# A change to a kernel

A Trainium2 kernel in raw Bass. Each change is traced through the code before it is run; then its result is given, and at the end why.

## The inputs

From the reference program:

~~~python
D_MODEL = 1024
BATCH = 1
SEQ = 512
DEPTH = 1
MIX_WIDTH = D_MODEL
ATT_WIDTH = MIX_WIDTH // 2
ATT_HEAD_DIM = 64
ATT_HEADS = ATT_WIDTH // ATT_HEAD_DIM
ROT_DIM = ATT_HEAD_DIM // 4
ROPE_THETA = 500000.0
MOBA_BLOCK = 256
MOBA_TOPK = 3
Q_CHUNK = 128
MLSTM_WIDTH = MIX_WIDTH - ATT_WIDTH
MLSTM_HEADS = 4
MLSTM_HEAD_DIM = MLSTM_WIDTH // MLSTM_HEADS
MLSTM_CHUNK = 64
CONV_WIDTH = 4
NORM_EPS = 1e-6
IN_SPLITS = (ATT_WIDTH,) * 4 + (MLSTM_WIDTH,) * 5 + (MLSTM_HEADS,) * 2
kernel_name = 'hybrid_moba_mlstm_block'
_drawn_inputs = setup_inputs
def setup_inputs(seed: int = 0) -> dict:
    key = jax.random.key(seed)
    ks = jax.random.split(key, 12)
    f32 = jnp.float32
    nrm = lambda k, shape: jax.random.normal(k, shape, f32)
    in_cols = sum(IN_SPLITS)
    return {
        'x': nrm(ks[0], (BATCH, SEQ, D_MODEL)),
        'pre_norm_g': 1.0 + 0.05 * nrm(ks[1], (DEPTH, D_MODEL)),
        'w_in': nrm(ks[2], (DEPTH, D_MODEL, in_cols)) * D_MODEL ** -0.5,
        'mlstm_i_bias': 0.1 * nrm(ks[3], (DEPTH, MLSTM_HEADS)),
        'mlstm_f_bias': jnp.linspace(3.0, 6.0, MLSTM_HEADS, dtype=f32)[None, :] + 0.01 * nrm(ks[4], (DEPTH, MLSTM_HEADS)),
        'conv_w': nrm(ks[5], (DEPTH, CONV_WIDTH, 2 * MLSTM_WIDTH)) * CONV_WIDTH ** -0.5,
        'conv_b': 0.01 * nrm(ks[6], (DEPTH, 2 * MLSTM_WIDTH)),
        'attn_out_g': 1.0 + 0.05 * nrm(ks[7], (DEPTH, ATT_WIDTH)),
        'mlstm_out_g': 1.0 + 0.05 * nrm(ks[8], (DEPTH, MLSTM_WIDTH)),
        'w_out': nrm(ks[9], (DEPTH, MIX_WIDTH, D_MODEL)) * MIX_WIDTH ** -0.5,
        'post_norm_g': 1.0 + 0.05 * nrm(ks[10], (DEPTH, D_MODEL)),
    }
def setup_inputs(seed=0):
    import zlib
    import numpy as np
    out = dict(_drawn_inputs(seed))
    spreads = {}
    factors = {'mlstm_i_bias': 200.0, 'conv_b': 8.0, 'mlstm_out_g': 12.237, 'attn_out_g': 3.435}
    for name, (base, spread) in spreads.items():
        noise = np.random.default_rng([zlib.crc32(name.encode()), seed]).standard_normal(out[name].shape)
        drawn = base * np.exp(spread * noise) if base else spread * noise
        out[name] = jnp.asarray(drawn.astype(out[name].dtype))
    for name, factor in factors.items():
        out[name] = (out[name] * factor).astype(out[name].dtype)
    return out
~~~

## The kernel

This version passes the check below. Parts that the changes do not touch are left out, as marked.

~~~python
from contextlib import ExitStack
import numpy as np
import concourse.bass as bass
from concourse import mybir
F32 = mybir.dt.float32
F32R = mybir.dt.float32r
ALU = mybir.AluOpType
ACT = mybir.ActivationFunctionType
P = 128
SEQ = 512
D = 1024
NT = SEQ // P
NK = D // P
AW = 512
AH, DH = 8, 64
MH, MD = 4, 128
MV = MD + 2
ROT = DH // 4
HALF = ROT // 2
KCONV = 4
EPS = 1e-6
FAR = -1e30
BIG = 3e38
Q_SCALE = DH ** -0.5
K_SCALE = MD ** -0.5
AQ, AK, AV, AZ, MQ, MK, MVC, MO, MZ, MG = (AW * i for i in range(10))
SLOTS = [("in", "cols", k, MVC) for k in range(NK)]
for _h in range(MH):
    for _c in (MQ, MK):
        SLOTS += [("in", "heads", k, _c + _h * MD) for k in (0, 4)]
for _c in (AZ, AK, AV, AQ, MZ, MO):
    SLOTS += [("in", "cols", k, _c) for k in range(NK)]
for _r in (4, 0):
    SLOTS += [("out", "cols", _r + k, c * AW) for c in range(2) for k in range(4)]
S_MV, S_QK, S_AZ, S_AK, S_AV, S_AQ, S_MZ, S_MO, S_OM, S_OA = 0, 8, 24, 32, 40, 48, 56, 64, 72, 80
NSLOT = len(SLOTS)
RAW = 4
RING = 8
AHEAD = 6
X_AFTER = {3: 1, 5: 2, 7: 3}
R_PRE, R_AG, R_MG, R_CB, R_CW, R_END = 0, 8, 12, 16, 24, 56
F_E, F_U, F_ACC, F_PM, F_END = 0, 5120, 6152, 7176, 8200
F_X = 0
F_SC, F_SM, F_P, F_YA, F_XR, F_Y = 0, 1024, 2048, 3072, 4096, 6144
R_QK, R_MV, R_P = 0, 4096, 8256
R_KT, R_V, R_QT, R_PT, R_SIZE = 0, 4096, 8192, 12288, 14336
E_AT = [0, 2048, 3584, 4608]
P_AT = [0, 512, 896, 1152]
NU = NT * AH
U_AZ, U_AK, U_AV, U_AQ, U_MZ, U_MO, U_OM = 12, 16, 20, 24, 28, 32, 36
UNIT_SLOT = {3: S_QK, 15: S_AK, 19: S_AV, 23: S_AQ, 27: S_MZ, 31: S_MO, 35: S_OM, 42: S_OM + 4, 43: S_OA}
UNIT_SLOT.update({4 + n: S_QK + 2 * n + 2 for n in range(2 * MH)})
HEAD_AT = (S_QK + 8, S_QK + 12, S_QK + 17, S_QK + 22)
PE_ST = {HEAD_AT[h] + j: (h, j) for h in range(MH) for j in range(NT)}
PE_PV = {HEAD_AT[h] + NT + q: (h, q) for h in range(MH) for q in range(2)}
LAG_T, LAG_PV = 2, 3
EVENTS = {}
PRIORITY = ("q_T", "z_part", "om", "oa", "cut", "ya", "ya_sq", "ya_ms", "ya_gate", "z", "om_out", "y", "y_ms", "y_fin", "turn")
def _event(step, kind, *what):
    EVENTS.setdefault(step, []).append((kind, what))
_event(0, "q_T", 2)
_event(1, "q_T", 3)
Z_END = [0] + [3 * n - 1 for n in range(1, 2 * NT)]
for _n in range(1, 2 * NT):
    for _k in range(NK):
        _event(Z_END[_n] - 2 + _k // 3, "z_part", _n, _k)
        if _n in (NT - 1, 2 * NT - 1):
            _event(Z_END[_n] - 2 + _k // 3, "cut", (S_MO if _n == NT - 1 else S_OM) + _k)
    _event(Z_END[_n], "z", _n)
OM_START = Z_END[-1] + 1
for _n in range(2 * NT):
    for _k in range(4):
        _event(OM_START + _n, "om", _n, _k)
        if _n // 2 == NT - 1:
            _event(OM_START + _n, "cut", S_OA + 4 * (_n % 2) + _k)
    _event(OM_START + _n, "om_out", _n)
TURNS = [(Z_END[NT + _t] + 1, "ym", _t) for _t in range(NT)]
TURNS += [(OM_START + 1, "ya", 0), (OM_START + 2, "ya", 1), (AH * 3 + LAG_PV + 4, "ya", 2), (AH * 4 + LAG_PV + 2, "ya", 3)]
for _n, _turn in enumerate(TURNS):
    _event(_turn[0], "turn", _n)
OA_STEPS = ((30,) * 4 + (32,) * 4, (35,) * 4 + (36,) * 4, (37,) * 4 + (38,) * 4, (39,) * 8)
for _i, _steps in enumerate(OA_STEPS):
    _s = AH * _i + AH - 1 + LAG_PV
    _late = int(_i < NT - 1)
    _event(_s, "ya", _i)
    _event(_s + _late, "ya_sq", _i)
    _event(_s + 1 + _late, "ya_ms", _i)
    _event(_s + 2 + _late, "ya_gate", _i)
    for _k in range(8):
        _event(_steps[_k], "oa", _i, _k)
        if _k % 4 == 3:
            _event(_steps[_k], "y", _i, _k // 4)
    _event(_steps[-1] + 1, "y_ms", _i)
    _event(_steps[-1] + 2, "y_fin", _i)
STEPS = max(EVENTS) + 1
for _s in EVENTS:
    EVENTS[_s].sort(key=lambda e: PRIORITY.index(e[0]))
def _sharers():
    users, where, last, now = [("z", 0)], {}, {0: ("q", 0), 1: ("q", 1)}, 1
    for s in range(STEPS):
        starts = {"z_part": "z", "om": "om", "oa": "oa"}
        for kind, what in EVENTS.get(s, ()):
            if kind in starts and what[-1] % (NK if kind == "z_part" else 4) == 0:
                users.append((starts[kind], 2 * what[0] + what[1] // 4 if kind == "oa" else what[0]))
        users += [(kind, what[0]) for kind, what in EVENTS.get(s, ()) if kind == "turn"]
    for user in users:
        at = 1 - now
        if user[0] != "turn":
            now = at
        where[user] = (at, last[at])
        last[at] = user
    return where
SHARED = _sharers()
def unit(u):
    return NT - 1 - u // AH, u % AH
def build(nc, x, pre_g, w_in, i_bias, f_bias, conv_w, conv_b, attn_g, mlstm_g, w_out, post_g, rope, out):
    with ExitStack() as ctx:
        def sb(name, shape, dt=F32):
            return ctx.enter_context(nc.sbuf_tensor(name, shape, dt))
        def sem(name):
            return ctx.enter_context(nc.semaphore(name))
        xT_hi = sb("xT_hi", [P, NK, SEQ], F32R)
        xT_lo = sb("xT_lo", [P, NK, SEQ], F32R)
        w_raw = sb("w_raw", [P, RAW, AW])
        w_hi = sb("w_hi", [P, RING, AW], F32R)
        w_lo = sb("w_lo", [P, RING, AW], F32R)
        farena = sb("farena", [P, F_END])
        rarena = sb("rarena", [P, R_SIZE], F32R)
        silu_az = sb("silu_az", [P, NT, AW])
        gy = sb("gy", [P, 2, NT, AW])
        post = sb("post", [P, D])
        tmp = sb("tmp", [P, 2, AW])
        rbc = sb("rbc", [P, SEQ])
        junk = sb("junk", [P, D], mybir.dt.bfloat16)
        ident = sb("ident", [P, P])
        ones = sb("ones", [P, P])
        causal = sb("causal", [P, SEQ])
        causalT = sb("causalT", [P, P])
        rope_sb = sb("rope_sb", [P, NT, 2 * ROT])
        rtmp = sb("rtmp", [P, 2, AH * ROT])
        prow = sb("prow", [R_AG, P])
        prow2 = sb("prow2", [R_END - R_AG, P])
        pcol = sb("pcol", [P, R_END])
        wg_raw = sb("wg_raw", [P, NK, 8])
        wg_hi = sb("wg_hi", [P, NK, 32], F32R)
        wg_lo = sb("wg_lo", [P, NK, 32], F32R)
        bias8 = sb("bias8", [P, 8])
        bias32 = sb("bias32", [P, 32])
        bcol = sb("bcol", [16, 2])
        aT = sb("aT", [P, NT, 16])
        emt = sb("emt", [P, NT, MH])
        ssx = sb("ssx", [P, NT])
        msx = sb("msx", [P, NT])
        rx = sb("rx", [P, NT])
        mhalf = sb("mhalf", [P, NT])
        bns = sb("bns", [P, 2, 6])
        mva = sb("mva", [P, 2, 2])
        den = sb("den", [P, 2])
        iden = sb("iden", [P, 2])
        vs1 = sb("vs1", [P, 2])
        vs2 = sb("vs2", [P, 2])
        vr = sb("vr", [P, 2])
        hsc = sb("hsc", [P, 2])
        mx = sb("mx", [P, NU])
        rsum = sb("rsum", [P, NU])
        rrec = sb("rrec", [P, NU])
# ... lines 167 to 172 left out
        bank = [ctx.enter_context(nc.psum_tensor(f"bank{i}", [P, 512], F32)) for i in range(8)]
        def f_part(at, *shape):
            n = int(np.prod(shape))
            v = farena[:, at:at + n]
            return v if len(shape) == 1 else v.rearrange("p (a b) -> p a b", a=shape[0]) if len(shape) == 2 \
                else v.rearrange("p (a b c) -> p a b c", a=shape[0], b=shape[1])
        def r_part(at, *shape):
            n = int(np.prod(shape))
            v = rarena[:, at:at + n]
            return v if len(shape) == 1 else v.rearrange("p (a b) -> p a b", a=shape[0]) if len(shape) == 2 \
                else v.rearrange("p (a b c) -> p a b c", a=shape[0], b=shape[1])
        x_sb = f_part(F_X, NT, D)
# ... lines 185 to 193 left out
        pm_lo = r_part(R_P + 2560, 2, 1280)
        gate, ym = gy[:, 0], gy[:, 1]
        rows = [gy[0:16, i // 4, i % 4, :] for i in range(8)]
        gate_rows = gy[0:32, 1, 2, :]
# ... lines 198 to 202 left out
        prob = f_part(F_P, 2, SEQ)
        ya = f_part(F_YA, 2, AW)
        xr = f_part(F_XR, 2, D)
        yb = f_part(F_Y, 2, D)
        yg = (tmp[:].rearrange("p a c -> p (a c)"), f_part(F_SM, D))
        kT_hi = r_part(R_KT, 4, SEQ)
        kT_lo = r_part(R_KT + 4 * SEQ, 4, SEQ)
        v_hl = r_part(R_V, NT * AH, 2 * DH)
        qT = r_part(R_QT, 2 * NT, AW)
        pT = r_part(R_PT, 4, SEQ)
        g_dram = nc.dram_tensor("g_rows", (16, SEQ), F32, kind="Internal").ap()
# ... lines 214 to 322 left out
        def projected(eng, p):
            if p in UNIT_SLOT:
                eng.wait_ge(w_used, UNIT_SLOT[p])
            else:
                eng.wait_ge(proj_ps, sum(1 for q in range(p + 1) if q not in UNIT_SLOT))
        def shared(kind, n):
            return bank[SHARED[kind, n][0]]
        def turn_tile(n):
            step, kind, i = TURNS[n]
            return (0, i) if kind == "ym" else (4, NT - 1 - i)
        def store(sp, i):
            t = NT - 1 - i
            for c in range(2):
                cols = slice(c * AW, (c + 1) * AW)
                sp.wait_ge(out_ready, 2 * i + c + 1)
                sp.dma_start(out[0, t * P:(t + 1) * P, cols], xr[:, i % 2, cols]).then_inc(out_done[i], 16)
# ... lines 339 to 341 left out
            def load_x(t):
                sp.dma_start(x_sb[:, t, :], x2[t * P:(t + 1) * P, :]).then_inc(x_in[t], 16)
# ... lines 344 to 380 left out
        def _(g):
            def rows_of(p):
                return p.rearrange("o (c p) -> (o c) p", p=P)
# ... lines 384 to 409 left out
            def rsqrt(dst, src):
                return g.tensor_tensor(dst, src, mhalf[:, 0:src.shape[1]], ALU.pow)
# ... lines 412 to 424 left out
            def pm_low(n):
                h, j = n // NT, n % NT
                w = SEQ - P * j
                g.wait_ge(pm_hi_done, n + 1)
                part = (slice(None), h % 2, slice(P_AT[j], P_AT[j] + w))
                g.tensor_tensor(pm_lo[part], pm[:, n % 2, 0:w], pm_hi[part].bitcast(F32), ALU.subtract)\
                    .then_inc(pm_lo_done, 1)
# ... lines 432 to 437 left out
            def z_gate(n):
                t = n - NT
                g.wait_ge(z_done, n + 1)
                g.tensor_tensor(gate[:, t, :], gate[:, t, :], tmp[:, t % 2, :], ALU.mult).then_inc(gate_mul, 1)
                g.wait_ge(gate_mul, t + 1)
                if t == 0:
                    g.wait_ge(ym_done, 2 * MH)
                g.tensor_tensor(ym[:, t, :], ym[:, t, :], gate[:, t, :], ALU.mult).then_inc(ym_gated, 1)
            for s in range(STEPS):
                for kind, what in EVENTS.get(s, ()):
                    i = what[0]
                    if kind == "z" and i >= NT:
                        z_gate(i)
                    elif kind == "ya_ms":
                        g.wait_ge(msa_done, i + 1)
                        rsqrt(ra[:, i:i + 1], msa[:, i:i + 1]).then_inc(ra_done, 1)
                    elif kind == "y_ms":
                        g.wait_ge(msy_done, i + 1)
                        rsqrt(ry[:, i:i + 1], msy[:, i:i + 1]).then_inc(ry_done, 1)
        def az_evac(a, t):
            projected(a, U_AZ + t)
            a.activation(silu_az[:, t, :], bank[t][:], ACT.Silu, scale=rx[:, t:t + 1]).then_inc(az_done, 1)
        def z_evac(a, n):
            t = n % NT
            projected(a, U_MZ + n)
            if n >= NT + 2:
                a.wait_ge(gate_mul, t - 1)
            a.activation(gate[:, t, :] if n < NT else tmp[:, t % 2, :], shared("z", n)[:],
                         ACT.Silu if n < NT else ACT.Sigmoid, scale=rx[:, t:t + 1]).then_inc(z_done, 1)
        def om_evac(a, n):
            t, c = n // 2, n % 2
            projected(a, U_OM + n)
            a.wait_ge(turn_ps, t + 1)
            a.wait_ge(ym_gated, t + 1)
            a.activation(y_mlstm[:, c, t, :], shared("om", n)[:], ACT.Copy).then_inc(om_done, 1)
        def kt_high(a, t):
            a.wait_ge(kt_ps, t + 1)
            a.activation(kT_hi[:, :, t * P:(t + 1) * P], bank[6 + t % 2][:].rearrange("p (k c) -> p k c", k=4),
                         ACT.Copy).then_inc(kt_hi, 1)
        @block.scalar
        def _(a):
            links = [0]
            def link(ins):
                links[0] += 1
                ins.then_inc(achain, 1)
                a.wait_ge(achain, links[0])
            def cut(n):
                if n >= NSLOT:
                    return
                a.wait_ge(raw_in[n % RAW], 16 * (n // RAW + 1))
                if n >= RING:
                    a.wait_ge(w_used, n - RING + 1)
                a.activation(w_hi[:, n % RING, :], w_raw[:, n % RAW, :], ACT.Copy).then_inc(w_hi_done, 1)
            def x_hi(n):
                t, j = n // 2, n % 2
                a.wait_ge(xt_scaled, n + 1)
                a.activation(xT_hi[:, 4 * j:4 * j + 4, t * P:(t + 1) * P],
                             tmp[:, n % 2, :].rearrange("p (k c) -> p k c", k=4), ACT.Copy).then_inc(xt_hi, 1)
            def x_squares(t):
                if t:
                    a.wait_ge(ssx_done, t)
                a.wait_ge(x_in[t], 16 if t else 32)
                a.activation(junk[:], x_sb[:, t, :], ACT.Square, accum_out=ssx[:, t:t + 1]).then_inc(ssx_done, 1)
            def mv_high(t):
                projected(a, t)
                a.wait_ge(rx_done, 1)
                a.activation(mv_hi[:, t, :, 0:MD], bank[t][:].rearrange("p (h d) -> p h d", h=MH), ACT.Copy,
                             scale=rx[:, t:t + 1]).then_inc(mv_hi_done, 1)
            x_hi(0)
            cut(0)
            x_hi(1)
            for n in range(1, NK):
                cut(n)
            x_hi(2)
            x_hi(3)
# ... lines 513 to 522 left out
            for n in range(RING, RING + 4):
                cut(n)
            a.wait_ge(fgate_ps, 1)
            a.wait_ge(bcol_done, 1)
# ... lines 527 to 532 left out
            def decays(j):
                a.wait_ge(g_masked, j + 1)
                for h in range(MH):
                    a.activation(decay[j][:, h, :], decay[j][:, h, :], ACT.Exp,
                                 bias=aT[:, j, 4 * j + h:4 * j + h + 1]).then_inc(decay_done, 1)
            def conv_silu(n):
                a.wait_ge(conv_done, n + 1)
                a.activation(cacc[:, n % 2, :], cacc[:, n % 2, :], ACT.Silu).then_inc(silu_done, 1)
                a.wait_ge(silu_done, n + 1)
                if n >= 4:
                    a.wait_ge(st_ps, 4 * (n // 2 - 1))
                a.activation(qk_hi[:, n % 4, :], cacc[:, n % 2, :], ACT.Copy).then_inc(qk_hi_done, 1)
            def pm_high(n):
                h, j = n // NT, n % NT
                w = SEQ - P * j
                a.wait_ge(pm_done, n + 1)
                if h >= 2:
                    a.wait_ge(mpv_ps, 2 * (h - 1))
                a.activation(pm_hi[:, h % 2, P_AT[j]:P_AT[j] + w], pm[:, n % 2, 0:w], ACT.Copy).then_inc(pm_hi_done, 1)
            for b in range(S_QK, S_AV):
                if b == S_AK:
                    for t in range(NT):
                        az_evac(a, t)
                if b == S_QK:
                    cut(b + AHEAD - 2)
                    cut(b + AHEAD - 1)
                cut(b + AHEAD)
                if b == S_QK + 6:
                    a.wait_ge(aT_done, 1)
                    a.activation(emt[:], bank[6][:, 0:NT * 32].rearrange("p (t c) -> p t c", t=NT)[:, :, 16:16 + MH],
                                 ACT.Exp).then_inc(emt_done, 1)
                if b in (S_QK + 6, S_QK + 7):
                    for j in range(2):
                        decays(2 * (b - S_QK - 6) + j)
                if b % 2 == 1 and S_QK + 3 <= b < S_QK + 3 + 4 * MH:
                    conv_silu((b - S_QK - 3) // 2)
                if b in PE_ST:
                    h, j = PE_ST[b]
                    pm_high(h * NT + j)
            for b in range(S_AV, S_MZ):
                if b == S_AV:
                    for t in range(NT):
                        projected(a, U_AK + t)
                        a.activation(keys[:, t, :], bank[t][:], ACT.Copy, scale=rx[:, t:t + 1]).then_inc(k_raw, 1)
                if b == S_AQ:
                    for t in range(NT):
                        projected(a, U_AV + t)
                        a.activation(v_hl[:, t * AH:(t + 1) * AH, 0:DH], bank[t][:].rearrange("p (h d) -> p h d", h=AH),
                                     ACT.Copy, scale=rx[:, t:t + 1]).then_inc(v_hi_done, 1)
                cut(b + AHEAD)
                if S_AV + 2 <= b < S_AV + 6:
                    kt_high(a, b - S_AV - 2)
            def q_copy(i):
                t = NT - 1 - i
                projected(a, U_AQ + i)
                a.activation(queries[:, i, :], bank[i][:], ACT.Copy, scale=rx[:, t:t + 1]).then_inc(q_raw, 1)
            def q_high(i):
                a.wait_ge(qt_ps, i + 1)
                a.activation(qT[:, 2 * i, :], bank[4 + i][:], ACT.Copy).then_inc(qt_hi, 1)
            def turn_high(n):
                k, t = turn_tile(n)
                a.wait_ge(turn_scaled, n + 1)
                projected(a, U_MO + t)
                a.activation(xT_hi[:, k:k + 4, t * P:(t + 1) * P], turned[:, n % 2, :].rearrange("p (k c) -> p k c", k=4),
                             ACT.Copy).then_inc(turn_hi, 1)
            squares = {"ya": 0, "y": 0}
            def junk_free():
                a.wait_ge(ssx_done, NT)
                for kind, done in (("ya", ssa_done), ("y", ssy_done)):
                    if squares[kind]:
                        a.wait_ge(done, squares[kind])
            q_copy(0)
            q_copy(1)
            cut(S_MZ + AHEAD)
            q_copy(2)
            cut(S_MZ + AHEAD + 1)
            q_copy(3)
            q_high(0)
            q_high(1)
            z_evac(a, 0)
            for s in range(STEPS):
                if s < NU:
                    n = (unit(s)[0] + 1) * P
                    a.wait_ge(masked, s + 1)
                    if s >= 2:
                        a.wait_ge(pt_ps, s - 1)
                    a.activation(prob[:, s % 2, 0:n], sm[:, s % 2, 0:n], ACT.Exp, scale=-1.0, bias=mx[:, s:s + 1],
                                 accum_out=rsum[:, s:s + 1]).then_inc(prob_done, 1)
                for kind, what in EVENTS.get(s, ()):
                    if kind == "z":
                        z_evac(a, *what)
                    elif kind == "om_out":
                        om_evac(a, *what)
                u = s - LAG_T
                if 0 <= u < NU:
                    n = (unit(u)[0] + 1) * P
                    a.wait_ge(pt_ps, u + 1)
                    if u >= 2:
                        a.wait_ge(pv_ps, u - 1)
                    a.activation(pT[:, 2 * (u % 2), 0:n], bank[4 + u % 2][:, 0:n], ACT.Copy).then_inc(pt_hi, 1)
                for kind, what in EVENTS.get(s, ()):
                    i = what[0]
                    if kind == "q_T":
                        q_high(i)
                    elif kind == "cut":
                        cut(i)
                    elif kind == "turn":
                        turn_high(i)
                    elif kind == "ya_sq":
                        a.wait_ge(ya_done, i + 1)
                        junk_free()
                        squares["ya"] += 1
                        a.activation(junk[:, 0:AW], ya[:, i % 2, :], ACT.Square,
                                     accum_out=ssa[:, i:i + 1]).then_inc(ssa_done, 1)
                    elif kind == "y":
                        i, c = what
                        a.wait_ge(y_done, 2 * i + c + 1)
                        junk_free()
                        squares["y"] += 1
                        a.activation(junk[:, 0:AW], yb[:, i % 2, c * AW:(c + 1) * AW], ACT.Square,
                                     accum_out=ssy[:, 2 * i + c:2 * i + c + 1]).then_inc(ssy_done, 1)
        @block.vector
        def _(v):
            links = [0]
            def link(ins):
                links[0] += 1
                ins.then_inc(vchain, 1)
                v.wait_ge(vchain, links[0])
            def f32(ap):
                return ap.bitcast(F32)
            def cut(n):
                if n >= NSLOT:
                    return
                v.wait_ge(w_hi_done, n + 1)
                v.tensor_tensor(w_lo[:, n % RING, :], w_raw[:, n % RAW, :], f32(w_hi[:, n % RING, :]),
                                ALU.subtract).then_inc(w_lo_done, 1)
            def scaled(dst, src, row):
                return v.tensor_tensor(dst.rearrange("p (k c) -> p k c", k=4), src.rearrange("p (k c) -> p k c", k=4),
                                       pcol[:, row:row + 4].unsqueeze(2).to_broadcast([P, 4, P]), ALU.mult)
            def mv_low(t):
                v.wait_ge(mv_hi_done, t + 1)
                v.wait_ge(mv_ones, 2)
                v.scalar_tensor_tensor(out=mv_lo[:, t, :, 0:MD], in0=bank[t][:].rearrange("p (h d) -> p h d", h=MH),
                                       scalar=rx[:, t:t + 1], in1=f32(mv_hi[:, t, :, 0:MD]), op0=ALU.mult,
                                       op1=ALU.subtract).then_inc(mv_lo_done, 1)
            v.wait_ge(par_ps, 1)
            v.tensor_copy(pcol[:, 0:R_AG], bank[3][:, 0:R_AG]).then_inc(par_done, 1)
            v.wait_ge(par_done, 1)
            def x_scale(n):
                v.wait_ge(xt_ps, n + 1)
                if n >= 2:
                    v.wait_ge(xt_lo, n - 1)
                scaled(tmp[:, n % 2, :], bank[4 + n % 4][:], R_PRE + 4 * (n % 2)).then_inc(xt_scaled, 1)
            def x_low(n):
                t, j = n // 2, n % 2
                part = (slice(None), slice(4 * j, 4 * j + 4), slice(t * P, (t + 1) * P))
                v.wait_ge(xt_hi, n + 1)
                v.tensor_tensor(xT_lo[part], tmp[:, n % 2, :].rearrange("p (k c) -> p k c", k=4), f32(xT_hi[part]),
                                ALU.subtract).then_inc(xt_lo, 1)
            def x_cut(t):
                for n in (2 * t, 2 * t + 1):
                    x_scale(n)
                for n in (2 * t, 2 * t + 1):
                    x_low(n)
            x_scale(0)
            x_scale(1)
            x_low(0)
            for n in range(4):
                cut(n)
            x_low(1)
            for n in range(4, NK):
                cut(n)
            x_cut(1)
            x_cut(2)
            v.wait_ge(wg_in, 16)
            v.wait_ge(bias_in, 32)
            for q in range(2):
                raw = wg_raw[:, :, 4 * q:4 * q + 4].unsqueeze(2).to_broadcast([P, NK, NT, MH])
                hi = wg_hi[:, :, 16 * q:16 * q + 16].rearrange("p k (j h) -> p k j h", j=NT)
                lo = wg_lo[:, :, 16 * q:16 * q + 16].rearrange("p k (j h) -> p k j h", j=NT)
                link(v.tensor_copy(hi, raw))
                v.tensor_tensor(lo, raw, f32(hi), ALU.subtract).then_inc(wg_done, 1)
                v.tensor_copy(bias32[:, 16 * q:16 * q + 16].rearrange("p (j h) -> p j h", j=NT),
                              bias8[:, 4 * q:4 * q + 4].unsqueeze(1).to_broadcast([P, NT, MH])).then_inc(bias32_done, 1)
            x_cut(3)
            v.wait_ge(par2_ps, 1)
            v.tensor_copy(pcol[:, R_AG:], bank[3][:, 0:R_END - R_AG]).then_inc(par_done, 1)
            v.wait_ge(ssx_done, NT)
            v.tensor_scalar(msx[:], ssx[:], 1.0 / D, EPS, ALU.mult, ALU.add).then_inc(msx_done, 1)
            v.wait_ge(rx_done, 1)
            for t in range(NT):
                v.tensor_scalar(rbc[:, t * P:(t + 1) * P], ident[:], rx[:, t:t + 1], None,
                                ALU.mult).then_inc(diag_done, 1)
            for t in range(NT - 1):
                mv_low(t)
            cut(RING)
            cut(RING + 1)
            v.wait_ge(rbc_ps, 1)
            v.tensor_copy(rbc[:], bank[7][:]).then_inc(rbc_done, 1)
# ... lines 732 to 739 left out
            v.wait_ge(bcol_done, 1)
            cut(RING + 2)
            cut(RING + 3)
            v.wait_ge(fgate_ps, 1)
            v.tensor_scalar(rows[6], rows[6], bcol[:, 0:1], None, ALU.add).then_inc(igate_done, 1)
# ... lines 745 to 762 left out
            def conv_in(n):
                u = upad[:, n % 2, :]
                projected(v, 4 + n)
                v.wait_ge(rbc_done, 1)
                if n >= 2:
                    v.wait_ge(conv_done, n - 1)
                v.tensor_tensor(u[:, KCONV - 1:KCONV - 1 + SEQ], bank[n % 4][:], rbc[:], ALU.mult).then_inc(u_done, 1)
# ... lines 770 to 785 left out
            def qk_low(n):
                v.wait_ge(qk_hi_done, n + 1)
                v.tensor_tensor(qk_lo[:, n % 4, :], cacc[:, n % 2, :], f32(qk_hi[:, n % 4, :]),
                                ALU.subtract).then_inc(qk_lo_done, 1)
            def weighted(h, j):
                n = h * NT + j
                w = SEQ - P * j
                v.wait_ge(st_ps, n + 1)
                v.wait_ge(decay_done, MH * NT)
                if n >= 2:
                    v.wait_ge(pm_lo_done, n - 1)
                v.scalar_tensor_tensor(out=pm[:, n % 2, 0:w], in0=bank[4 + n % 2][:, 0:w], scalar=K_SCALE,
                                       in1=decay[j][:, h, :], op0=ALU.mult, op1=ALU.mult).then_inc(pm_done, 1)
# ... lines 799 to 816 left out
            def head_norm(n):
                h, t0 = n // 2, 2 * (n % 2)
                pv = bank[6 + n % 2][:, 0:2 * MV].rearrange("p (t c) -> p t c", t=2)
                v.wait_ge(vr_done, n + 1)
                link(v.tensor_tensor(hsc[:], vr[:], iden[:], ALU.mult))
                for q in range(2):
                    ins = v.tensor_scalar(ym[:, t0 + q, h * MD:(h + 1) * MD], pv[:, q, 0:MD], mva[:, q, 0:1],
                                          hsc[:, q:q + 1], ALU.subtract, ALU.mult)
                ins.then_inc(ym_done, 1)
            for b in range(S_QK, S_AV):
                if b == S_QK:
                    cut(b + AHEAD - 2)
                    cut(b + AHEAD - 1)
                cut(b + AHEAD)
                if b == S_QK + 2:
                    v.wait_ge(gcol_ps, 1)
                    v.tensor_copy(aT[:], bank[6][:, 0:NT * 32].rearrange("p (t c) -> p t c", t=NT)[:, :, 0:16])\
                        .then_inc(aT_done, 1)
                if b % 2 == 1 and b < S_AZ:
                    conv_in((b - S_QK) // 2)
                if b in PE_ST:
                    weighted(*PE_ST[b])
                if b % 2 == 1 and b < S_AZ:
                    conv((b - S_QK) // 2)
                if b % 2 == 0 and S_QK + 4 <= b < S_QK + 4 + 4 * MH:
                    qk_low((b - S_QK - 4) // 2)
                if b - 1 in PE_PV:
                    head_norm(2 * PE_PV[b - 1][0] + PE_PV[b - 1][1])
                if b in PE_PV:
                    head_stats(2 * PE_PV[b][0] + PE_PV[b][1])
            def rope(buf, t):
                xs = buf.rearrange("p (h d) -> p h d", h=AH)
                ra_, rb = (rtmp[:, q, :].rearrange("p (h d) -> p h d", h=AH) for q in range(2))
                def table(at, n):
                    return rope_sb[:, t, at:at + n].unsqueeze(1).to_broadcast([P, AH, n])
                v.tensor_tensor(ra_, xs[:, :, 0:ROT], table(0, ROT), ALU.mult)
                v.tensor_tensor(rb[:, :, 0:HALF], xs[:, :, HALF:ROT], table(ROT, HALF), ALU.mult)
                link(v.tensor_tensor(rb[:, :, HALF:ROT], xs[:, :, 0:HALF], table(ROT + HALF, HALF), ALU.mult))
                return v.tensor_tensor(xs[:, :, 0:ROT], ra_, rb, ALU.add)
            def kt_low(t):
                part = (slice(None), slice(None), slice(t * P, (t + 1) * P))
                v.wait_ge(kt_hi, t + 1)
                v.tensor_tensor(kT_lo[part], bank[6 + t % 2][:].rearrange("p (k c) -> p k c", k=4), f32(kT_hi[part]),
                                ALU.subtract).then_inc(kt_lo, 1)
            v.wait_ge(rope_in, 16)
            for b in range(S_AV, S_MZ):
                if b == S_AQ:
                    for t in range(NT):
                        part = v_hl[:, t * AH:(t + 1) * AH]
                        v.wait_ge(v_hi_done, t + 1)
                        v.scalar_tensor_tensor(out=part[:, :, DH:], in0=bank[t][:].rearrange("p (h d) -> p h d", h=AH),
                                               scalar=rx[:, t:t + 1], in1=f32(part[:, :, 0:DH]), op0=ALU.mult,
                                               op1=ALU.subtract).then_inc(v_lo_done, 1)
                cut(b + AHEAD)
                if S_AV <= b < S_AV + 4:
                    t = b - S_AV
                    v.wait_ge(k_raw, t + 1)
                    if t:
                        v.wait_ge(k_roped, t)
                    rope(keys[:, t, :], t).then_inc(k_roped, 1)
                if S_AV + 2 <= b < S_AV + 6:
                    kt_low(b - S_AV - 2)
            def q_rope(i):
                v.wait_ge(q_raw, i + 1)
                v.wait_ge(k_roped, NT)
                if i:
                    v.wait_ge(q_roped, i)
                rope(queries[:, i, :], NT - 1 - i).then_inc(q_roped, 1)
            def q_low(i):
                v.wait_ge(qt_hi, i + 1)
                v.tensor_tensor(qT[:, 2 * i + 1, :], bank[4 + i][:], f32(qT[:, 2 * i, :]),
                                ALU.subtract).then_inc(qt_lo, 1)
            def turn(n):
                k, t = turn_tile(n)
                part = (slice(None), slice(k, k + 4), slice(t * P, (t + 1) * P))
                v.wait_ge(turn_ps, n + 1)
                if n >= 2:
                    v.wait_ge(turn_lo, n - 1)
                scaled(turned[:, n % 2, :], shared("turn", n)[:], R_MG if TURNS[n][1] == "ym" else R_AG).then_inc(turn_scaled, 1)
                v.wait_ge(turn_hi, n + 1)
                v.tensor_tensor(xT_lo[part], turned[:, n % 2, :].rearrange("p (k c) -> p k c", k=4), f32(xT_hi[part]),
                                ALU.subtract).then_inc(turn_lo, 1)
            q_rope(0)
            q_rope(1)
            cut(S_MZ + AHEAD)
            q_low(0)
            cut(S_MZ + AHEAD + 1)
            q_rope(2)
            q_rope(3)
            q_low(1)
            for s in range(STEPS):
                if s < NU:
                    n = (unit(s)[0] + 1) * P
                    v.wait_ge(score_ps, s + 1)
                    if s >= 2:
                        v.wait_ge(prob_done, s - 1)
                    v.tensor_tensor_reduce(sm[:, s % 2, 0:n], bank[2 + s % 2][:, 0:n], causal[:, SEQ - n:], -Q_SCALE,
                                           BIG, ALU.add, ALU.min, mx[:, s:s + 1]).then_inc(masked, 1)
                u = s - LAG_T
                if 0 <= u < NU:
                    n = (unit(u)[0] + 1) * P
                    v.wait_ge(pt_hi, u + 1)
                    v.tensor_tensor(pT[:, 2 * (u % 2) + 1, 0:n], bank[4 + u % 2][:, 0:n],
                                    f32(pT[:, 2 * (u % 2), 0:n]), ALU.subtract).then_inc(pt_lo, 1)
                for kind, what in EVENTS.get(s, ()):
                    i = what[0]
                    if kind == "q_T":
                        q_low(i)
                    elif kind == "cut":
                        cut(i)
                    elif kind == "turn":
                        turn(i)
                    elif kind == "ya":
                        v.wait_ge(pv_ps, AH * (i + 1))
                        link(v.reciprocal(rrec[:, AH * i:AH * i + AH], rsum[:, AH * i:AH * i + AH]))
                        yv = ya[:, i % 2, :].rearrange("p (h d) -> p h d", h=AH)
                        for q in range(2):
                            link(v.tensor_reduce(yv[:, 4 * q:4 * q + 4, :],
                                                 bank[6 + q][:].rearrange("p (h a d) -> p h d a", h=4, a=2),
                                                 mybir.AxisListType.X, ALU.add))
                        v.tensor_tensor(yv, yv,
                                        rrec[:, AH * i:AH * i + AH].unsqueeze(2).to_broadcast([P, AH, DH]),
                                        ALU.mult).then_inc(ya_done, 1)
                    elif kind == "ya_ms":
                        v.wait_ge(ssa_done, i + 1)
                        v.tensor_scalar(msa[:, i:i + 1], ssa[:, i:i + 1], 1.0 / AW, EPS, ALU.mult, ALU.add)\
                            .then_inc(msa_done, 1)
                    elif kind == "ya_gate":
                        v.wait_ge(ra_done, i + 1)
                        v.scalar_tensor_tensor(out=ya[:, i % 2, :], in0=ya[:, i % 2, :], scalar=ra[:, i:i + 1],
                                               in1=silu_az[:, NT - 1 - i, :], op0=ALU.mult, op1=ALU.mult)\
                            .then_inc(ya_gated, 1)
                    elif kind == "y":
                        i, c = what
                        cols = slice(c * AW, (c + 1) * AW)
                        v.wait_ge(oa_ps, 2 * i + c + 1)
                        v.wait_ge(om_done, 2 * NT)
                        if i >= 2:
                            v.wait_ge(ssy_done, 2 * (i - 1))
                        v.tensor_tensor(yb[:, i % 2, cols], shared("oa", 2 * i + c)[:], y_mlstm[:, c, NT - 1 - i, :],
                                        ALU.add).then_inc(y_done, 1)
                        v.wait_ge(y_done, 2 * i + c + 1)
                        v.wait_ge(post_in, 16)
                        if i == 0:
                            v.wait_ge(gate_mul, NT)
                        elif i == 1:
                            v.wait_ge(prob_done, NU)
                        else:
                            v.wait_ge(out_ready, 2 * (i - 1))
                        v.tensor_tensor(yg[i % 2][:, cols], yb[:, i % 2, cols], post[:, cols],
                                        ALU.mult).then_inc(y_gained, 1)
                    elif kind == "y_ms":
                        v.wait_ge(ssy_done, 2 * i + 2)
                        link(v.tensor_tensor(msy[:, i:i + 1], ssy[:, 2 * i:2 * i + 1], ssy[:, 2 * i + 1:2 * i + 2],
                                             ALU.add))
                        v.tensor_scalar(msy[:, i:i + 1], msy[:, i:i + 1], 1.0 / D, EPS, ALU.mult, ALU.add)\
                            .then_inc(msy_done, 1)
                    elif kind == "y_fin":
                        v.wait_ge(ry_done, i + 1)
                        v.wait_ge(xr_in[i], 16)
                        v.wait_ge(y_gained, 2 * i + 2)
                        for c in range(2):
                            cols = slice(c * AW, (c + 1) * AW)
                            v.scalar_tensor_tensor(out=xr[:, i % 2, cols], in0=yg[i % 2][:, cols],
                                                   scalar=ry[:, i:i + 1], in1=xr[:, i % 2, cols], op0=ALU.mult,
                                                   op1=ALU.add).then_inc(out_ready, 1)
        @block.tensor
        def _(pe):
            def product(o, hi, lo, m_hi, m_lo, start, stop):
                pe.matmul(o, hi, m_hi, start=start, stop=False)
                pe.matmul(o, hi, m_lo, start=False, stop=False)
                return pe.matmul(o, lo, m_hi, start=False, stop=stop)
            def x_part(k, t):
                cols = slice(t * P, (t + 1) * P)
                return xT_hi[:, k, cols], xT_lo[:, k, cols]
            def w_part(n, cols=slice(0, AW)):
                return w_hi[:, n % RING, cols], w_lo[:, n % RING, cols]
            pe.wait_ge(ident_done, 1)
            pe.wait_ge(par_in, 16)
            pe.transpose(bank[3][:, 0:R_AG], prow[:], ident[0:R_AG, 0:R_AG]).then_inc(par_ps, 1)
            def turn_x(t):
                for n in (2 * t, 2 * t + 1):
                    j = n % 2
                    pe.wait_ge(x_in[t], 16 if t else 32)
                    if n >= 4:
                        pe.wait_ge(xt_scaled, n - 3)
                    for k in range(4):
                        mm = pe.transpose(bank[4 + n % 4][:, k * P:(k + 1) * P],
                                          x_sb[:, t, (4 * j + k) * P:(4 * j + k + 1) * P], ident[:])
                    mm.then_inc(xt_ps, 1)
            def mv_part(t, ks):
                for k in ks:
                    pe.wait_ge(xt_lo, 2 * t + 1 + k // 4)
                    pe.wait_ge(w_lo_done, k + 1)
                    mm = product(bank[t][:], *x_part(k, t), *w_part(k), k == 0, k == NK - 1)
                    if t == NT - 1:
                        mm.then_inc(w_used, 1)
                    elif k == NK - 1:
                        mm.then_inc(proj_ps, 1)
            turn_x(0)
# ... lines 1017 to 1048 left out
            def by_slot(n, k, nk, part, free):
                pe.wait_ge(w_lo_done, n + 1)
                for t in range(NT):
                    if k == 0:
                        free(t)
                    mm = product(bank[t][:], *part(k, t), *w_part(n), k == 0, k == nk - 1)
                    if k == nk - 1 and t < NT - 1:
                        mm.then_inc(proj_ps, 1)
                mm.then_inc(w_used, 1)
            def gate_cols():
                pe.wait_ge(grows_done, 1)
                for t in range(NT):
                    pe.transpose(bank[6][:, 32 * t:32 * t + 16], rows[5][:, t * P:(t + 1) * P], ident[0:16, 0:16])
                    mm = pe.transpose(bank[6][:, 32 * t + 16:32 * t + 32], rows[0][:, t * P:(t + 1) * P],
                                      ident[0:16, 0:16])
                mm.then_inc(gcol_ps, 1)
            def head_scores(h, j):
                n, q, kk = h * NT + j, 2 * (h % 2), 2 * (h % 2) + 1
                pe.wait_ge(qk_lo_done, 2 * h + 2)
                if n < 2:
                    pe.wait_ge(grows_done, 1)
                else:
                    pe.wait_ge(pm_done, n - 1)
                src = slice(j * P, (j + 1) * P)
                product(bank[4 + n % 2][:, 0:SEQ - j * P], qk_hi[:, kk, src], qk_lo[:, kk, src],
                        qk_hi[:, q, j * P:], qk_lo[:, q, j * P:], True, True).then_inc(st_ps, 1)
            def head_values(h, half):
# ... lines 1076 to 1078 left out
                if n == 0:
                    pe.wait_ge(emt_done, 1)
                elif n == 1:
                    pe.wait_ge(rbc_done, 1)
                else:
# ... lines 1084 to 1091 left out
            def mlstm(b):
                if b in PE_ST:
                    head_scores(*PE_ST[b])
                if b in PE_PV:
                    head_values(*PE_PV[b])
# ... lines 1097 to 1133 left out
            def shared_free(kind, n):
                before, m = SHARED[kind, n][1]
                pe.wait_ge({"q": q_raw, "z": z_done, "om": om_done, "oa": y_done, "turn": turn_scaled}[before], m + 1)
            def z_part(n, k):
                t, slot = n % NT, S_MZ + NK * (n // NT) + k
                if t == 0:
                    pe.wait_ge(w_lo_done, slot + 1)
                if k == 0:
                    shared_free("z", n)
                mm = product(shared("z", n)[:], *x_part(k, t), *w_part(slot), k == 0, k == NK - 1)
                if t == NT - 1:
                    mm.then_inc(w_used, 1)
                elif k == NK - 1:
                    mm.then_inc(proj_ps, 1)
            def om_part(n, k):
                t, slot = n // 2, S_OM + 4 * (n % 2) + k
                pe.wait_ge(turn_lo, t + 1)
                pe.wait_ge(w_lo_done, slot + 1)
                if k == 0:
                    shared_free("om", n)
                mm = product(shared("om", n)[:], *x_part(k, t), *w_part(slot), k == 0, k == 3)
                if t == NT - 1:
                    mm.then_inc(w_used, 1)
                elif k == 3:
                    mm.then_inc(proj_ps, 1)
            def turn_q(i):
                pe.wait_ge(q_roped, i + 1)
                pe.wait_ge(kt_lo, NT)
                for k in range(4):
                    mm = pe.transpose(bank[4 + i][:, k * P:(k + 1) * P], queries[:, i, k * P:(k + 1) * P], ident[:])
                mm.then_inc(qt_ps, 1)
            def turn(n):
                step, kind, i = TURNS[n]
                pe.wait_ge(ym_gated if kind == "ym" else ya_gated, i + 1)
                shared_free("turn", n)
                src = ym[:, i] if kind == "ym" else ya[:, i % 2]
                for k in range(4):
                    mm = pe.transpose(shared("turn", n)[:, k * P:(k + 1) * P], src[:, k * P:(k + 1) * P], ident[:])
                mm.then_inc(turn_ps, 1)
            def oa(i, k):
                c, kk = k // 4, k % 4
                pe.wait_ge(turn_lo, NT + i + 1)
                pe.wait_ge(w_lo_done, S_OA + k + 1)
                if kk == 0:
                    shared_free("oa", 2 * i + c)
                mm = product(shared("oa", 2 * i + c)[:], *x_part(4 + kk, NT - 1 - i), *w_part(S_OA + k), kk == 0,
                             kk == 3)
                if kk == 3:
                    mm.then_inc(oa_ps, 1)
            for k in range(4):
                z_part(0, k)
            turn_q(0)
            for k in range(4, NK):
                z_part(0, k)
            turn_q(1)
            for s in range(STEPS):
                events = EVENTS.get(s, ())
                if s < NU:
                    t, h = unit(s)
                    i, n, half = s // AH, (t + 1) * P, slice(DH * (h % 2), DH * (h % 2 + 1))
                    pe.wait_ge(qt_lo, i + 1)
                    if s < 2:
# ... lines 1196 to 1202 left out
                if 0 <= u < NU:
# ... lines 1204 to 1212 left out
                    mm.then_inc(pt_ps, 1)
                for kind, what in events:
                    if kind == "z_part":
                        z_part(*what)
                    elif kind == "om":
                        om_part(*what)
                    elif kind == "oa":
                        oa(*what)
                u = s - LAG_PV
                if 0 <= u < NU:
                    t, h = unit(u)
# ... lines 1224 to 1227 left out
                    if h == 0 and u:
                        pe.wait_ge(ya_done, u // AH)
                    for j in range(t + 1):
                        cols = slice(j * P, (j + 1) * P)
                        for q in range(2):
                            mm = pe.matmul(bank[6 + h // 4][:, h % 4 * P:(h % 4 + 1) * P], pT[:, 2 * (u % 2) + q, cols],
                                           v_hl[:, j * AH + h, :], start=j + q == 0, stop=j == t and q == 1)
                    mm.then_inc(pv_ps, 1)
                for kind, what in events:
                    if kind == "q_T":
                        turn_q(*what)
                    elif kind == "turn":
                        turn(*what)
_INS = ["x", "pre_norm_g", "w_in", "mlstm_i_bias", "mlstm_f_bias", "conv_w", "conv_b", "attn_out_g", "mlstm_out_g",
        "w_out", "post_norm_g"]
def rope_table():
    inv = np.power(np.float32(500000.0), -np.arange(HALF, dtype=np.float32) * np.float32(2.0) / np.float32(ROT))
    ang = np.arange(SEQ, dtype=np.float32)[:, None] * inv.astype(np.float32)[None, :]
    cos, sin = np.cos(ang), np.sin(ang)
    return np.concatenate([cos, cos, -sin, sin], axis=1).astype(np.float32)
def kernel(**inputs):
    import concourse.bacc as _bacc
    from concourse.bass_utils import run_bass_kernel_spmd as _run
    nc = _bacc.Bacc("TRN2", target_bir_lowering=False, num_devices=1)
    arrays = {f"in_{n}": np.ascontiguousarray(inputs[n]) for n in _INS}
    arrays["in_rope"] = rope_table()
    args = [nc.dram_tensor(n, a.shape, mybir.dt.from_np(a.dtype), kind="ExternalInput").ap() for n, a in arrays.items()]
    args.append(nc.dram_tensor("out_y", (1, SEQ, D), F32, kind="ExternalOutput").ap())
    build(nc, *args)
    r = _run(nc, [arrays], core_ids=[0])
    return r.results[0]["out_y"]
~~~

## The check

Each version is built for the chip and then run in the instruction-level simulator with its race detector on. The run must end, and the outputs must be finite and agree with the reference within bounds. A version can fail by a data race, a semaphore race, a deadlock, NaN or inf, wrong values, a read of memory that it has not written, or a refusal by the build. The simulator fills memory that was never written with NaN and refuses most reads of bytes that still belong to an earlier tile. The race detector takes semaphore waits and drains, with what follows from them, as order. Queue order serves between TensorE's matmuls and transposes, except in the row-tile case below; on another engine it does not order a compute instruction's write after an earlier compute instruction's read, whatever the distance. It also counts as data races, when nothing orders them, two engines on one PSUM bank and 32-partition quadrant, reads included; two matmuls from different row tiles of one tiling mode into one bank and quadrant; and two Pool instructions in which different Q7 cores both read or both write the same 16 partitions, the cores being counted from each operand's start partition. A wait on an engine's compute instruction covers its earlier compute instructions. Most reads of SBUF or PSUM bytes last written under another tensor's name are refused, padding included.

## Change 1, to the kernel above

~~~diff
--- before.py
+++ after.py
@@ -55,7 +55,7 @@
 PE_PV = {HEAD_AT[h] + NT + q: (h, q) for h in range(MH) for q in range(2)}
 LAG_T, LAG_PV = 2, 3
 EVENTS = {}
-PRIORITY = ("q_T", "z_part", "om", "oa", "cut", "ya", "ya_sq", "ya_ms", "ya_gate", "z", "om_out", "y", "y_ms", "y_fin", "turn")
+PRIORITY = ("q_T", "z_part", "om", "oa", "cut", "ya", "ya_sq", "ya_ms", "ya_gate", "z", "om_out", "y", "y_ms", "y_fin", "turn_cut", "turn")
 def _event(step, kind, *what):
     EVENTS.setdefault(step, []).append((kind, what))
 _event(0, "q_T", 2)
@@ -74,10 +74,11 @@
         if _n // 2 == NT - 1:
             _event(OM_START + _n, "cut", S_OA + 4 * (_n % 2) + _k)
     _event(OM_START + _n, "om_out", _n)
-TURNS = [(Z_END[NT + _t] + 1, "ym", _t) for _t in range(NT)]
-TURNS += [(OM_START + 1, "ya", 0), (OM_START + 2, "ya", 1), (AH * 3 + LAG_PV + 4, "ya", 2), (AH * 4 + LAG_PV + 2, "ya", 3)]
+TURNS = [(Z_END[NT + _t] + 2, "ym", _t) for _t in range(NT)]
+TURNS += [(OM_START + 3, "ya", 0), (OM_START + 5, "ya", 1), (AH * 3 + LAG_PV + 4, "ya", 2), (AH * 4 + LAG_PV + 2, "ya", 3)]
 for _n, _turn in enumerate(TURNS):
     _event(_turn[0], "turn", _n)
+    _event(_turn[0] + (_n < len(TURNS) - 1), "turn_cut", _n)
 OA_STEPS = ((30,) * 4 + (32,) * 4, (35,) * 4 + (36,) * 4, (37,) * 4 + (38,) * 4, (39,) * 8)
 for _i, _steps in enumerate(OA_STEPS):
     _s = AH * _i + AH - 1 + LAG_PV
@@ -636,7 +637,7 @@
                         q_high(i)
                     elif kind == "cut":
                         cut(i)
-                    elif kind == "turn":
+                    elif kind == "turn_cut":
                         turn_high(i)
                     elif kind == "ya_sq":
                         a.wait_ge(ya_done, i + 1)
@@ -924,7 +925,7 @@
                         q_low(i)
                     elif kind == "cut":
                         cut(i)
-                    elif kind == "turn":
+                    elif kind == "turn_cut":
                         turn(i)
                     elif kind == "ya":
                         v.wait_ge(pv_ps, AH * (i + 1))
~~~

### Trace

1. The diff, hunk by hunk.
 - `PRIORITY` gains `turn_cut` just before `turn`.
 - `TURNS`: the ym turns move to `Z_END[NT + _t] + 2`, and the first two ya turns to `OM_START + 3` and `+ 5`. This feeds `SHARED`, that is banks 0 and 1.
 - A `turn_cut` event is added one step after each turn, and in the same step for the last.
 - Scalar runs `turn_high` (`turned`, `xT_hi`, `turn_hi`) on `turn_cut`.
 - Vector runs `turn` (`turned`, `xT_lo`, `turn_scaled`, `turn_lo`) on `turn_cut`. The TensorE `turn` stays on `turn`.

2. Schedule numbers. `Z_END` = 0, 2, 5, 8, 11, 14, 17, 20, and `OM_START` = 21. Turns 0..7 sit at steps 13, 16, 19, 22, 24, 26, 31, 37. Their cuts sit at 14, 17, 20, 23, 25, 27, 32, 37. Unit om n runs at step 21 + n.

3. Does `ya` get overwritten before a later turn reads it? Turn 4 reads `ya[:, 0]` on TensorE at step 24. Vector rewrites it for i = 2 at step 26 after `v.wait_ge(pv_ps, AH * (i + 1))`, value 24, which TensorE's u = 23 raises at step 26, after the turn. Turn 5 at step 26 precedes `pv_ps` 32 at step 34. The wait on a later TensorE instruction covers the earlier read, so this closes.

4. Is `xT_hi` still needed when it is overwritten? `turn_high` has `projected(a, U_MO + t)`. For t = 0 that is z4, finished at step 11, with the cut at 14. For t = 3 it is `w_used` 72, met at step 20, with the cut at 23. Vector's `xT_lo` write follows `turn_hi`. Both are ordered.

5. Data for the consumers: `om_part` waits `turn_lo >= t + 1`. om0 at 21 needs cut 0 (14), om2 at 23 needs cut 1 (17), om4 at 25 needs cut 2 (20), om6 at 27 needs cut 3 (23). oa 0..3 at 30, 35, 37, 39 need cuts at 25, 27, 32, 37. All come in an earlier step.

6. Bank sharing, by hand through `_sharers()`, starting with `now` = 1:
 - z0 bank 0, z1 bank 1, z2 bank 0, z3 bank 1, z4 (step 9) bank 0, z5 (12) bank 1.
 - turn 0 (13) bank 0 after z4; z6 (15) bank 0 after turn 0.
 - turn 1 (16) bank 1 after z5; z7 (18) bank 1 after turn 1.
 - turn 2 (19) bank 0 after z6; om0 (21) bank 0 after turn 2.
 - step 22: om1 is added first, bank 1 after z7, `now` = 1. Then turn 3 takes bank 0 after om0.
 - step 23: om2 takes bank 0 after turn 3.

7. z6 waits `turn_scaled` 1 (cut at 14, use at 15). z7 waits 2 (17, then 18). om0 waits 3 (20, then 21). Each has a step between. om2 waits `turn_scaled` 4 at step 23, and vector's cut of turn 3 is also at step 23. Can vector reach it?

8. Vector in step 23, in order: `v.wait_ge(score_ps, 24)`, which TensorE's score of this step precedes om2 and can meet; then u = 21 with `v.wait_ge(pt_hi, u + 1)`, value 22; only then the events, with `turn(3)` raising `turn_scaled` to 4.

9. Who raises `pt_hi` to 22? Scalar in step 23. Its order is the `prob` activation, then the loop with `elif kind == "om_out": om_evac(a, *what)`, then the `pT` copy for u = 21 with `.then_inc(pt_hi, 1)`. Event `om_out` 2 is at `OM_START + 2` = 23, so `om_evac(a, 2)` comes first.

10. `om_evac(a, 2)` calls `projected(a, 38)`. Unit 38 is not in `UNIT_SLOT` (35, 42 and 43 are), so it waits on the `proj_ps` count that includes om2. That increment is on om2's k = 3 matmul. TensorE stands earlier, at k = 0, in `shared_free("om", 2)`, which is `pe.wait_ge(turn_scaled, 4)`.

11. The cycle is closed: vector waits for `pt_hi` 22, scalar waits for om2's `proj_ps`, TensorE waits for `turn_scaled` 4, and vector raises that only after its `pt_hi` wait. No early increment breaks it: `turn_scaled` rises once per `turn`, and turn 3 is the fourth. TensorE's transpose for turn 3 at step 22 waits `om_done` 1 (evacuated at step 21), so that part itself runs.

12. Does the old order avoid it? Turn 3 stood at step 21, after om0 in bank 0, so it took bank 1. om1 at step 22 then waited for `turn_scaled` 4, raised in step 21. A step lay between, and that separation is what the edit loses.

13. The definition of `turned` and the conditions of the `xr` load are left out, so overlap in the arena for the later cuts cannot be traced. The stop at step 23 comes from printed lines only. Apart from the bank that `shared` picks, no operand or shape changes, so nothing new speaks for a refusal by the build.

14. Weighing: the three-engine cycle at step 23 holds on every schedule, since each link is a semaphore wait placed ahead of the needed increment on an in-order engine queue. The buffer reuses in steps 3 and 4 are ordered. The forecast is a deadlock among TensorE, scalar and vector at step 23.

Verdict before the run: it deadlocks (chance of passing: 3 in 100).

### Result

The version deadlocked.

~~~text
DeadlockException: Deadlock detected!
simulate(): machine quiescent with 18 timeline(s) still parked — deadlock:
  Core 0: PE waits for DVE, DVE waits for ACT, ACT waits for PE.
  Core 0: PE is stuck at I-4105 (Matmult, kernel.py:987): turn_scaled (Sem174) is 3 and must be 
~~~

## Trying a fix

Steps 7 to 11 of the trace found this cycle. The message matches them: PE is stuck with `turn_scaled` at 3, and the missing value 4 is om2's wait at step 23; its remaining text is cut. The same slip recurs for turns 4 and 5, and turn 6 too is cut in the step of its bank's next user, so those places are mended too.

~~~diff
--- before.py
+++ after.py
@@ -76,5 +76,5 @@
     _event(OM_START + _n, "om_out", _n)
 TURNS = [(Z_END[NT + _t] + 2, "ym", _t) for _t in range(NT)]
-TURNS += [(OM_START + 3, "ya", 0), (OM_START + 5, "ya", 1), (AH * 3 + LAG_PV + 4, "ya", 2), (AH * 4 + LAG_PV + 2, "ya", 3)]
+TURNS += [(OM_START + 3, "ya", 0), (OM_START + 7, "ya", 1), (AH * 3 + LAG_PV + 3, "ya", 2), (AH * 4 + LAG_PV + 2, "ya", 3)]
 for _n, _turn in enumerate(TURNS):
     _event(_turn[0], "turn", _n)
@@ -623,6 +623,4 @@
                     if kind == "z":
                         z_evac(a, *what)
-                    elif kind == "om_out":
-                        om_evac(a, *what)
                 u = s - LAG_T
                 if 0 <= u < NU:
@@ -638,4 +636,6 @@
                     elif kind == "cut":
                         cut(i)
+                    elif kind == "om_out":
+                        om_evac(a, *what)
                     elif kind == "turn_cut":
                         turn_high(i)
~~~

With `om_out` behind the `pT` copy, `pt_hi` no longer depends on om2 or om4, so turns 3 and 4 can be cut at 23 and 25. Turn 5 at 28 avoids the weight cuts of 27 and is cut at 29, before oa0. Turn 6 at 30 is cut at 31, so `y` at 32 no longer stands before the cut that its matmul needs. The `ya` reads stay before their rewrites. Left-out arena layout and load waits are the remaining risk. Chance of passing: 85 in 100.

The patched version passed the check.

The run confirms that all waits of the patched version can be met; it was not run on a chip. The patch cures the fault and keeps a one-step delay for every turn but the last. It gives up the change's step 26 for turn 5 and step 31 for turn 6, and it puts `om_evac` behind the `pT` copy. Turn 6's cycle is a different slip: Vector's `y` stands before `turn_cut`. No run tested a hunk alone.

## Why change 1 failed

The deciding rule comes from the code: waits on in-order engine streams must not close a cycle. The Trainium skill's page on debugging hangs names an unsatisfiable set of semaphore waits as a cause of hangs, so a chip would hang too (not run).

In the first kernel each cut came in an earlier step than the bank's next user: turn 3 was cut in step 21 before `om` 1, turn 6 in 31 before `oa` at 32.

The trace in hindsight. The forecast was right. Steps 6 to 11 decided it, and the result confirms them. Step 13 left open the arena overlap of `turned` because its definition is not printed. The failing run stops too early to settle it; the patched version, with turn 5 two steps later and turn 6 one step earlier, passed the check, which speaks for its own schedule.

To carry over. When a change delays one engine's half of a shared-bank handoff into the step of the bank's next user, rerun the bank assignment. Then check, inside that step, that no wait ahead of the releasing increment depends, directly or through a third engine, on that next user's result.
